# A change to a kernel

A Trainium2 kernel in raw Bass. Each change is traced through the code before it is run; then its result is given, and at the end why.

## The inputs

From the reference program:

~~~python
D_MODEL = 1024
BATCH = 1
SEQ = 256
DEPTH = 2
HEAD_DIM = 64
A_HEADS = 4
IDX_HEADS = 8
IDX_DIM = 64
DSA_TOPK_MAX = 256
DSA_IDX_SCALE = (IDX_HEADS ** -0.5) * (IDX_DIM ** -0.5)
B_HEADS = 4
MOBA_BLOCK = 256
MOBA_TOPK = 3
MOBA_Q_CHUNK = 64
C_HEADS = 8
Q_BLOCK = 128
D_FF = 2816
ROPE_THETA = 10000.0
RMS_EPS = 1e-6
A_WIDTH = A_HEADS * HEAD_DIM
B_WIDTH = B_HEADS * HEAD_DIM
C_WIDTH = C_HEADS * HEAD_DIM
MIX_WIDTH = A_WIDTH + B_WIDTH + C_WIDTH
IN_SIZES = (A_WIDTH, HEAD_DIM, HEAD_DIM, IDX_HEADS * IDX_DIM, IDX_DIM, IDX_HEADS,
            B_WIDTH, B_WIDTH, B_WIDTH,
            C_WIDTH, C_WIDTH, C_WIDTH, C_HEADS, C_WIDTH)
IN_WIDTH = sum(IN_SIZES)
POOL_WIDTH = 512
POOL_WINDOWS = (2, 4, 8, 16)
POOL_GROUPS = len(POOL_WINDOWS)
POOL_GROUP_DIM = POOL_WIDTH // POOL_GROUPS
GLA_HEADS = 4
GLA_DK = 64
GLA_DV = 128
GLA_KEY_WIDTH = GLA_HEADS * GLA_DK
GLA_VAL_WIDTH = GLA_HEADS * GLA_DV
GLA_GATE_RANK = 16
GLA_GATE_TAU = 16.0
GLA_CHUNK = 64
MLA_HEADS = 8
def setup_inputs(seed=0):
    out = dict(first_inputs(seed))
    for name, value in second_inputs(seed + 1).items():
        if name != "x":
            out[name + "_2"] = value
    return out
def setup_inputs(seed=0):
    import zlib
    import numpy as np
    out = dict(_drawn_inputs(seed))
    spreads = {}
    factors = {'a_q_norm': 3.562,
     'a_k_norm': 3.149,
     'b_q_norm': 3.802,
     'b_k_norm': 4.117,
     'c_q_norm': 3.568,
     'c_k_norm': 3.326,
     'norm_post_mix_2': 2.733,
     'norm_post_ffn_2': 3.663,
     'pool_scale_2': 3.296,
     'gla_norm_2': 5.078,
     'mla_q_norm_2': 8.0,
     'mla_kv_norm_2': 8.0}
    for name, (base, spread) in spreads.items():
        noise = np.random.default_rng([zlib.crc32(name.encode()), seed]).standard_normal(out[name].shape)
        drawn = base * np.exp(spread * noise) if base else spread * noise
        out[name] = __import__('jax').numpy.asarray(drawn.astype(out[name].dtype))
    for name, factor in factors.items():
        out[name] = (out[name] * factor).astype(out[name].dtype)
    return out
~~~

## The kernel

This version passes the check below. Parts that the changes do not touch are left out, as marked.

~~~python
from contextlib import ExitStack
import math
import numpy as np
import concourse.bass as bass
from concourse import mybir
F32 = mybir.dt.float32
F32R = mybir.dt.float32r
BF16 = mybir.dt.bfloat16
I32 = mybir.dt.int32
U32 = mybir.dt.uint32
ALU = mybir.AluOpType
ACT = mybir.ActivationFunctionType
AX_X = mybir.AxisListType.X
P = 128
SEQ, D, DEPTH = 256, 1024, 2
TT = SEQ // P
KC = D // P
F = 2816
STEPS = F // 256
EPS = 1e-6
NEG = -1e30
RING = 3
STATS_FFN, STATS_MIX = 6, 0
# ... lines 24 to 34 left out
def column_parts(widths):
    out, c0 = [], 0
    for n in widths:
        out += [(c0, n, k, kc) for k, kc in ([(0, 8)] if n <= 256 else [(0, 4), (4, 4)])]
# ... lines 39 to 42 left out
def groups_of(parts):
    cols = sorted({c for c, *_ in parts})
    return [(cols.index(c), k + kc == 8) for c, _, k, kc in parts]
# ... lines 46 to 92 left out
def ffn_parts(gate, gate0, up, up0, down, l):
    out = []
    for j in range(STEPS):
        out += [(gate, l, 0, KC, gate0 + 256 * j, 256), (up, l, 0, KC, up0 + 256 * j, 256)]
    for q in range(KC // 2):
        out += [(down, l, k * P, kc, 256 * q, 256) for k, kc in ((0, 8), (8, 8), (16, 6))]
    return out
def program_parts():
    parts, stages = [], []
    for l in range(DEPTH):
        for tag in ("f1", "mix", "f2"):
            stages.append((tag, l, len(parts)))
            if tag == "mix":
                parts += [("w_in", l, k * P, kc, c, n) for c, n, k, kc in WIN1]
                parts += [("w_out", l, k * P, kc, c, n) for c, n, k, kc in WOUT1]
# ... lines 108 to 110 left out
    for l in range(DEPTH):
        stages.append(("mix2", l, len(parts)))
        parts += [("w_in_2", l, k * P, kc, c, n) for c, n, k, kc in WIN2]
# ... lines 114 to 117 left out
        parts += [("w_o_2", l, k * P, kc, c, n) for c, n, k, kc in WO2]
# ... lines 119 to 121 left out
PARTS, STAGES = program_parts()
NP_ = len(PARTS)
MIXERS = ("mix", "mix2")
FFN_BEFORE = [sum(t not in MIXERS for t, _, _ in STAGES[:s]) for s in range(len(STAGES))]
MIXERS_BEFORE = [s - FFN_BEFORE[s] for s in range(len(STAGES))]
POSTS_BEFORE = [sum(t in ("mix2", "ff2") for t, _, _ in STAGES[:r]) for r in range(len(STAGES))]
H_BEFORE = [KC * r - 4 * sum(t == "mix2" for t, _, _ in STAGES[:r]) + 4 * sum(t == "ff2" for t, _, _ in STAGES[:r]) for r in range(len(STAGES))]
CHUNKS = [sum({"mix": 7, "mix2": 6}.get(t, 4) for t, _, _ in STAGES[:s]) for s in range(len(STAGES))]
SQUARES = [KC + KC * s + KC * POSTS_BEFORE[s] for s in range(len(STAGES))]
# ... lines 131 to 136 left out
def build(nc, w, out):
    with ExitStack() as ctx:
# ... lines 139 to 151 left out
        rows = sb("rows", [P, TT, D])
# ... lines 153 to 156 left out
        stat = sb("stat", [P, 212])
# ... lines 158 to 164 left out
        ps = ctx.enter_context(nc.psum_tensor("ps", [P, 8, 512], F32))
# ... lines 166 to 174 left out
        def sem(name):
            return ctx.enter_context(nc.semaphore(name))
        raw_in = [sem(f"raw_in{i}") for i in range(RING)]
        high_ready, low_ready, part_used = sem("high_ready"), sem("low_ready"), sem("part_used")
        const_in, tables_in, gains_in, setup_done = sem("const_in"), sem("tables_in"), sem("gains_in"), sem("setup_done")
        x_in = [sem(f"x_in{i}") for i in range(2)]
        small1_in, small2_in, pos_in = sem("small1_in"), sem("small2_in"), sem("pos_in")
# ... lines 182 to 189 stand in the diff
        pT_before = [0, 1, 3, 4, 6, 7, 9, 10, 12]
        S = {n: sem(n) for n in (
            "post_mean", "post_root", "turn_done", "thi_ready", "tlo_ready", "rows_ready", "gmean", "groot",
            "proj_ready", "normed", "rope_ready", "cqk_ready", "qkT_done", "qkT_ready",
            "idx_done", "relu_ready", "idx_used", "mask_ready", "absz_ready", "ln_ready", "logf_ready",
            "cum_done", "aug_ready", "scores_done", "max_ready", "exp_ready", "pT_done", "pT_ready", "o_done",
            "o_ready", "poolT_done", "poolT_ready", "poolY_done", "poolY_ready", "a1T_done", "a1T_ready",
# ... lines 197 to 203 left out
        def view(buf, i):
            _, _, _, kc, _, n = PARTS[i]
            return buf[:, i % RING, 0:kc * n].rearrange("p (k n) -> p k n", k=kc)
# ... lines 207 to 213 left out
        def split_lo(dve, i):
            if i >= NP_:
                return
            dve.wait_ge(high_ready, i + 1)
            s, n = i % RING, n_of(i)
            nc.vector.tensor_tensor(w_lo[:, s, 0:n], raw[:, s, 0:n], w_hi[:, s, 0:n].bitcast(F32),
                                    ALU.subtract).then_inc(low_ready, 1)
        def wait_chunk(engine, s, c):
            tag, _, i0 = STAGES[s]
# ... lines 223 to 227 left out
            elif tag == "mix2":
# ... lines 229 to 232 left out
            elif c % 2:
                engine.wait_ge(part_used, i0 + 2 * STEPS + 3 * (c // 2) + 3)
# ... lines 235 to 246 left out
        def region(a, shape):
# ... lines 248 to 251 left out
            elif len(shape) == 3:
                v = v.rearrange("p (a b c) -> p a b c", a=shape[0], b=shape[1])
            return v
        acc, row_b = region(18464, (SEQ,)), region(18720, (SEQ,))
        gained = region(11264, (KC, SEQ))
# ... lines 257 to 270 left out
        gates = region(5472, (TT, 3 * D))
# ... lines 272 to 281 left out
        q_decT, k_invT = (ffn_tmp[:, 512 * x:512 * x + 512].rearrange("p (a b) -> p a b", a=2) for x in range(2))
        state = region(12640, (2, 3, P))
        qf = proj2[:, :, 0:768]
        k_full = proj2[:, :, 768:1536]
        v2 = proj2[:, :, 1536:2048]
        mla_qT, mla_kT = region(15712, (8, SEQ)), region(11616, (8, SEQ))
        mla_o = ffn_tmp[:, 0:1024].rearrange("p (t n) -> p t n", t=TT)
# ... lines 289 to 295 stand in the diff
        w_idx = stat[:, 192:208].rearrange("p (t n) -> p t n", t=TT)
        def head_gain(l):
            return small1[:, l, 0:384].rearrange("p (a b) -> p a b", a=6)
        def neg_max(b):
            return stat[:, 144 + 8 * (b % 4):148 + 8 * (b % 4)]
        def row_sum(b):
            return stat[:, 148 + 8 * (b % 4):152 + 8 * (b % 4)]
# ... lines 303 to 351 left out
        QK_UNITS = [((12, 13), ("cqk_ready", 1), 0), ((14, 15), ("cqk_ready", 1), 1), ((3, 4), ("rope_ready", 1), 2),
# ... lines 353 to 358 left out
        def _(sp):
# ... lines 360 to 362 left out
            for i in range(NP_):
# ... lines 364 to 366 left out
                for tag, l, i0 in STAGES:
# ... lines 368 to 370 left out
            for q in range(KC // 2):
                sp.wait_ge(out_ready, q + 1)
# ... lines 373 to 378 left out
        def matmul_pair(bank, w_h, w_l, hl, start, stop):
            nc.tensor.matmul(ps[:, bank, :], w_h, hl.rearrange("p x n -> p (x n)"), start=start, stop=False, skip_group_check=True)
            return nc.tensor.matmul(ps[:, bank, 0:SEQ], w_l, hl[:, 0, :], start=False, stop=stop, skip_group_check=True)
        @block.tensor
        def _(pe):
            due = Due()
            def part_ready(i):
                pe.wait_ge(low_ready, i + 1)
            def stats_sum(bank):
                pe.wait_ge(acc_ready, due("acc_ready"))
                for t in range(TT):
                    m = nc.tensor.matmul(ps[:, bank, t:t + 1], acc[:, t * P:(t + 1) * P], ones_col[:, 0:1], start=True,
                                         stop=True, skip_group_check=True)
                m.then_inc(sum_done, 1)
            def to_rows(bank, col):
                for t in range(TT):
                    m = nc.tensor.matmul(ps[:, bank, SEQ + t * P:SEQ + (t + 1) * P], col[:, t:t + 1].to_broadcast([P, P]), ident,
                                         start=True, stop=True, skip_group_check=True)
                m.then_inc(bcast_done, 1)
            def ffn(i0, post_norm):
                x0 = due("xlo_ready", KC) - KC
                u0 = due("up_free", 2 * STEPS) - 2 * STEPS
                h0 = due("hidlo_ready", STEPS) - STEPS
                for p in range(2 * STEPS):
                    i = i0 + p
                    part_ready(i)
                    if p >= 3:
                        pe.wait_ge(up_free, u0 + p - 2)
# ... lines 407 to 422 stand in the diff
                for q in range(KC // 2):
                    if q == 1:
                        pe.wait_ge(up_free, u0 + 2 * STEPS)
                    for n, (k0, kc) in enumerate(((0, 8), (8, 8), (16, 6))):
                        i = i0 + 2 * STEPS + 3 * q + n
                        part_ready(i)
                        hi, lo = view(w_hi, i), view(w_lo, i)
                        for c in range(2):
                            for k in range(kc):
                                if q == 0 and c == 0 and (k0 + k) % 2 == 0:
                                    pe.wait_ge(hidlo_ready, h0 + (k0 + k) // 2 + 1)
                                m = matmul_pair(down_bank(2 * q + c), hi[:, k, c * P:(c + 1) * P], lo[:, k, c * P:(c + 1) * P],
                                                hid_hl[:, k0 + k, :, :], k0 + k == 0, k0 + k == FF - 1)
                            if n == 2 and c == 0:
                                m.then_inc(chunk_done, 1)
# ... lines 438 to 445 stand in the diff
                    pe.wait_ge(*ready[t])
                    for c in range(n):
                        m = nc.tensor.transpose(ps[:, bank + c // 2, (c % 2) * SEQ + t * P:(c % 2) * SEQ + (t + 1) * P],
                                                src[:, t, o + c * P:o + (c + 1) * P], ident)
                        if t == TT - 1 and (c % 2 == 1 or c == n - 1):
                            m.then_inc(S["turn_done"], 1)
            def whole_x(c):
# ... lines 453 to 455 left out
            def project(i, banks, chunks, o=0, opens=True, closes=True, free=None, ready=None, x=whole_x, between=None):
                part_ready(i)
                if free is not None:
                    pe.wait_ge(*free)
                n_all = PARTS[i][5]
                hi, lo = view(w_hi, i), view(w_lo, i)
                for t in range(TT):
                    if t == 1 and between is not None:
                        between()
                    for c0 in range(0, n_all, 512):
                        n = min(512, n_all - c0)
                        for c in range(chunks):
                            if t == 0 and c0 == 0 and ready is not None and ready(o + c) is not None:
                                pe.wait_ge(*ready(o + c))
                            a_hi, a_lo = x(o + c)
                            m = matmul3(banks(t, c0, n), a_hi[:, t * P:(t + 1) * P], a_lo[:, t * P:(t + 1) * P], hi[:, c, c0:c0 + n], lo[:, c, c0:c0 + n],
                                        opens and c == 0, closes and c == chunks - 1)
                m.then_inc(part_used, 1)
            def pair_bank(m):
                return lambda t, c0, n: ps[:, 4 + 2 * (m % 2) + t, 0:n]
            def project_group(i0, parts, m, x0):
                (g, last), (_, _, c, kc) = groups_of(parts)[m], parts[m]
# ... lines 478 to 487 stand in the diff
                part_ready(i)
                hi, lo = view(w_hi, i), view(w_lo, i)
                last = m == 3 or parts is WO2 and m == 2
                for n in range(n_all // P):
                    c = c0 // P + n
                    if n in held:
                        pe.wait_ge(*held[n])
                    if last and c >= 4:
                        pe.wait_ge(read[0], read[1] + c - 3)
                    for k in range(kc):
                        if n == 0 and ready is not None and k % 2 == 0:
                            pe.wait_ge(S["tlo_ready"], ready + k // 2 + 1)
# ... lines 500 to 503 left out
                        mm = nc.tensor.matmul(mixer_out(c), hs[1], mk[:, 0, :], start=False, stop=last and k == kc - 1, skip_group_check=True)
                    if last and n < n_all // P - 1:
                        mm.then_inc(chunk_done, 1)
                mm.then_inc(part_used, 1)
            def attend(mdue, batches, early=None):
                nb = len(batches)
                for i in range(nb + 2):
                    if i < nb:
# ... lines 512 to 514 left out
                        for pair in ((0, 1), (2, 3)):
                            for k in pair:
                                q, key = b["main"][k]
                                nc.tensor.matmul(score_bank(i, k, b["nk"]), q, key, start=True, stop=False, skip_group_check=True)
                            for k in pair:
# ... lines 520 to 545 left out
            def mixer1(s, i0):
                mdue = Due()
                pe.wait_ge(tables_in, 16)
                pe.wait_ge(sets_clear, MIXERS_BEFORE[s])
                x0 = due("xlo_ready", KC) - KC
                due("root_ready")
                def qk_turn(u):
                    blks, ready, bank = QK_UNITS[u]
                    pe.wait_ge(S[ready[0]], ready[1])
                    for x, bl in enumerate(blks):
                        for t in range(TT):
                            tr = nc.tensor.transpose(ps[:, bank, x * SEQ + t * P:x * SEQ + (t + 1) * P], row_block(bl, t), ident)
# ... lines 558 to 568 left out
                def scores(i):
# ... lines 570 to 572 left out
                    for pair in ((0, 1), (2, 3)):
                        for k in pair:
                            q, key = b["main"][k]
                            nc.tensor.matmul(score_bank(0, k, b["nk"]), q, key, start=True, stop=False, skip_group_check=True)
                        for k in pair:
# ... lines 578 to 606 left out
                def after_part(m):
# ... lines 608 to 654 left out
                    if m == 14:
# ... lines 656 to 662 left out
                        turn([(S["gated"], 1), (S["gated"], 2)], 4, mixed, o=4 * P, bank=4)
                for m in range(len(WIN1)):
                    project_group(i0, WIN1, m, x0)
# ... lines 666 to 672 left out
                turn([(S["o_ready"], 6)] * 2, 2, mixed, bank=3)
# ... lines 674 to 679 left out
                turn([(S["o_ready"], 8)] * 2, 2, mixed, o=2 * P, bank=3)
                project_out(i0 + 15, WOUT1, 3, 3, read=(h_ready, H_BEFORE[s]))
            def mixer2(s, l, i0):
                mdue = Due()
                pe.wait_ge(tables_in, 16)
                pe.wait_ge(sets_clear, MIXERS_BEFORE[s])
                x0 = due("xlo_ready", KC) - KC
                due("root_ready")
# ... lines 688 to 713 left out
                def gla_sums():
# ... lines 715 to 721 left out
                    for pair in range(2):
                        for t in range(TT):
                            m = nc.tensor.matmul(ps[:, 0, pair * 4 + t * 2:pair * 4 + t * 2 + 2], la[:, t, pair * P:(pair + 1) * P],
                                                 cst("chunk_of"), start=True, stop=True, skip_group_check=True)
                    m.then_inc(S["cums_done"], 1)
                def gla_turn():
                    pe.wait_ge(S["decayed_ready"], 3)
                    pe.wait_ge(S["exps_ready"], 4)
                    for x, src in enumerate((q_dec, k_inv)):
                        for pair in range(2):
                            for t in range(TT):
                                m = nc.tensor.transpose(ps[:, 1 + x, pair * SEQ + t * P:pair * SEQ + (t + 1) * P],
                                                        src[:, t, pair * P:(pair + 1) * P], ident)
# ... lines 735 to 779 left out
                for m in range(len(WIN2)):
                    project_group(i0, WIN2, m, x0)
# ... lines 782 to 786 left out
                for m in range(2):
                    project(k + m, pair_bank(m), 4, x=branch_x, ready=lambda c: None if c % 2 else (S["branch_lo"], c // 2 + 1), free=(S["proj_ready"], 11 + m))
                pe.wait_ge(S["tlo_ready"], 3)
                for m in range(2):
                    project(k + 2 + m, pair_bank(m), 3, free=(S["branch_used"], m + 1))
                project(k + 4, lambda t, c0, n: ps[:, 2 * t + c0 // 512, 0:n], 2, 3)
                pe.wait_ge(S["branch_lo"], 3)
                project(k + 5, pair_bank(0), 4, x=branch_x, free=(S["up_ready"], 2))
# ... lines 795 to 805 left out
                project(k + 6, pair_bank(1), 4, x=branch_x, free=(S["up_ready"], 4))
# ... lines 807 to 816 left out
                project(k + 7, pair_bank(0), 4, 4, ready=lambda c: None if c % 2 else (S["tlo_ready"], 4 + (c - 4) // 2))
                project(k + 8, pair_bank(1), 4, 4, between=turn_first)
                k += 9
                project_out(k, WO2, 0, 5, held={2: (S["branch_used"], 6)})
                turn([(S["branch_used"], 6)] * 2, 4, merged, o=4 * P, bank=2)
                project_out(k, WO2, 1)
                project_out(k, WO2, 2, 7)
                project_out(k, WO2, 3, read=(gained_ready, KC * POSTS_BEFORE[s]))
                stats_sum(STATS_MIX)
                pe.wait_ge(root_ready, due("root_ready"))
                to_rows(STATS_MIX, post)
            pe.wait_ge(const_in, 16)
            pe.wait_ge(setup_done, 2)
            for s, (tag, l, i0) in enumerate(STAGES):
                if tag == "mix":
                    mixer1(s, i0)
                elif tag == "mix2":
# ... lines 834 to 837 left out
        def _(act):
            due = Due()
            def next_x(s, c, wait=True):
                if wait:
                    act.wait_ge(h_ready, due("h_ready"))
# ... lines 843 to 845 left out
            def post_gain(s, c, src):
                nc.scalar.activation(gained[:, c, :], src, ACT.Copy, scale=gains[:, POST_GAIN[s], c:c + 1]).then_inc(gained_ready, 1)
            def turned_hi(mdue, n, gain, dst, o=0, bank=0):
                for c in range(n):
                    if c % 2 == 0:
                        act.wait_ge(S["turn_done"], mdue("turn_done"))
                    m = nc.scalar.activation(dst[:, o + c, 0, :], ps[:, bank + c // 2, (c % 2) * SEQ:(c % 2 + 1) * SEQ], ACT.Copy,
# ... lines 853 to 855 left out
            def after_post(s):
                if s + 1 == len(STAGES):
# ... lines 858 to 862 left out
            def ffn(s, i0, post_norm):
                due("root_ready")
                for p in range(2 * STEPS):
                    split_hi(act, i0 + p + 3)
                    if p % 2 == 0:
                        act.wait_ge(scaled_ready, due("scaled_ready"))
                        nc.scalar.activation(g_tmp, g_tmp, ACT.Silu).then_inc(silu_ready, 1)
                    else:
                        act.wait_ge(hid_ready, due("hid_ready"))
# ... lines 872 to 876 left out
                for q in range(KC // 2):
                    split_hi(act, i0 + 2 * STEPS + 3 * q + 3)
                    split_hi(act, i0 + 2 * STEPS + 3 * q + 4)
                    for c in (2 * q, 2 * q + 1):
                        if post_norm:
                            act.wait_ge(h_ready, due("h_ready"))
                            square(gained[:, c, :], c)
# ... lines 884 to 887 left out
                    if q < KC // 2 - 1:
                        split_hi(act, i0 + 2 * STEPS + 3 * q + 5)
                        if post_norm:
                            for c in (2 * q, 2 * q + 1):
                                post_gain(s, c, gained[:, c, :])
                if post_norm:
                    for c in (KC - 2, KC - 1):
                        post_gain(s, c, gained[:, c, :])
                    due("root_ready")
# ... lines 897 to 900 left out
                split_hi(act, i0 + 2 * STEPS + 14)
# ... lines 902 to 911 left out
            def evacuate(i0, parts, m, dst, kinds, dst2=None):
                (g, last), (c0, n, _, _) = groups_of(parts)[m], parts[m]
                if not last:
                    return
                act.wait_ge(part_used, i0 + m + 1)
                if g == 0:
                    act.wait_ge(root_ready, due("root_ready"))
                for a, b, func in kinds:
# ... lines 920 to 922 left out
                    for t in range(TT):
                        d = dst2[:, t, a - GATES:b - GATES] if dst2 is not None and a >= GATES else dst[:, t, a:b]
                        e = nc.scalar.activation(d, ps[:, 4 + 2 * (g % 2) + t, a - c0:b - c0], func, scale=rstd[:, t:t + 1])
                e.then_inc(S["proj_ready"], 1)
            def mixer1(s, l, i0):
# ... lines 928 to 930 left out
                act.wait_ge(sets_clear, MIXERS_BEFORE[s])
# ... lines 932 to 936 left out
                def qk_copy(u):
                    blks, _, bank = QK_UNITS[u]
# ... lines 939 to 941 left out
                    if blks[0] >= 12:
                        x = blks[0] // 16
                        e = nc.scalar.activation(dst, ps[:, bank, 0:n], ACT.Copy, scale=c_gain[:, x:x + 1])
                    else:
                        e = nc.scalar.copy(dst, ps[:, bank, 0:n])
# ... lines 947 to 967 left out
                def after_part(m):
# ... lines 969 to 1014 left out
                    if m == 14:
# ... lines 1016 to 1022 left out
                        turned_hi(mdue, 4, ones_col, m_hl, o=4, bank=4)
# ... lines 1024 to 1034 left out
                turned_hi(mdue, 2, ones_col, m_hl, bank=3)
# ... lines 1036 to 1038 left out
                turned_hi(mdue, 2, ones_col, m_hl, o=2, bank=3)
# ... lines 1040 to 1044 left out
            def mixer2(s, l, i0):
# ... lines 1046 to 1048 left out
                act.wait_ge(sets_clear, MIXERS_BEFORE[s])
# ... lines 1050 to 1123 left out
                turned_hi(mdue, 4, ones_col, m_hl, o=4, bank=2)
# ... lines 1125 to 1132 left out
                due("root_ready")
# ... lines 1134 to 1153 left out
            for s, (tag, l, i0) in enumerate(STAGES):
                if tag == "mix":
                    mixer1(s, l, i0)
                elif tag == "mix2":
# ... lines 1158 to 1161 left out
        def _(dve):
            due = Due()
            chain = [0]
            def step(ins):
                chain[0] += 1
                ins.then_inc(dve_step, 1)
                dve.wait_ge(dve_step, chain[0])
            def inverse_root(mdue, dst, sums_, n):
                nc.vector.tensor_scalar(dst, sums_, 1 / n, EPS, ALU.mult, ALU.add).then_inc(S["gmean"], 1)
                dve.wait_ge(S["groot"], mdue("groot"))
            def next_x_lo(s, c):
                dve.wait_ge(xhi_ready, due("xhi_ready"))
                nc.vector.scalar_tensor_tensor(x_lo(c), h[:, c, :], gains[:, s, c:c + 1], x_hi(c).bitcast(F32), ALU.mult,
                                               ALU.subtract).then_inc(xlo_ready, 1)
            def add_square(c):
                dve.wait_ge(sq_ready, due("sq_ready"))
                if c == 0:
                    return
                m = nc.vector.tensor_tensor(acc, squares[:, 0, :] if c == 1 else acc, squares[:, c, :], ALU.add)
                if c == KC - 1:
                    m.then_inc(acc_ready, 1)
                else:
                    step(m)
# ... lines 1185 to 1216 stand in the diff
                if not last:
                    next_x_lo(s + 1, KC - 2)
                    next_x_lo(s + 1, KC - 1)
                    for c in range(KC):
                        add_square(c)
            def turned_lo(mdue, n, gain, dst, o=0, bank=0):
                for c in range(n):
                    if c % 2 == 0:
                        dve.wait_ge(S["thi_ready"], mdue("thi_ready"))
                    m = nc.vector.scalar_tensor_tensor(dst[:, o + c, 1, :], ps[:, bank + c // 2, (c % 2) * SEQ:(c % 2 + 1) * SEQ],
# ... lines 1227 to 1229 left out
            def ffn(s, i0, post_norm_):
                def both(dst, p):
                    dve.wait_ge(part_used, i0 + p + 1)
                    b = pair_banks(p)
                    taken = STEPS * FFN_BEFORE[s] + p // 2
                    if taken and p % 2 == 0:
                        dve.wait_ge(hid_ready, taken)
                    elif taken:
                        dve.wait_ge(hidlo_ready, taken)
                    return nc.vector.tensor_reduce(dst.rearrange("p (f n) -> p f n", f=2), ps[:, b:b + 2, :].rearrange("p b (x n) -> p b n x", x=2),
                                                   AX_X, ALU.add).then_inc(up_free, 1)
                def scaled_gate(j):
                    dve.wait_ge(up_free, 2 * STEPS * FFN_BEFORE[s] + 2 * j + 1)
                    g2 = g_tmp.rearrange("p (f n) -> p f n", f=2)
                    nc.vector.tensor_tensor(g2, g2, row_b.unsqueeze(1).to_broadcast([P, 2, SEQ]), ALU.mult).then_inc(scaled_ready, 1)
                def hidden(j):
                    dve.wait_ge(up_free, 2 * STEPS * FFN_BEFORE[s] + 2 * j + 2)
                    dve.wait_ge(silu_ready, due("silu_ready"))
                    nc.vector.tensor_tensor(u_tmp, g_tmp, u_tmp, ALU.mult).then_inc(hid_ready, 1)
                def hidden_lo(j):
                    dve.wait_ge(hidhi_ready, due("hidhi_ready"))
# ... lines 1251 to 1253 left out
                token_roots(STATS_FFN)
                due("root_ready")
                split_lo(dve, i0 + 3)
                both(u_tmp, 1)
                row_factor(STATS_FFN)
                scaled_gate(0)
                split_lo(dve, i0 + 4)
                hidden(0)
                for j in range(1, STEPS):
# ... lines 1263 to 1265 left out
                    split_lo(dve, i0 + 2 * j + 3)
                    both(u_tmp, 2 * j + 1)
                    hidden(j)
                    split_lo(dve, i0 + 2 * j + 4)
                    if s == 0 and j == 1:
                        rope2_angles()
# ... lines 1272 to 1278 stand in the diff
                        wait_chunk(dve, s, c)
                        m = nc.vector.tensor_reduce(t, ps[:, b, :].rearrange("p (x n) -> p n x", x=2), AX_X, ALU.add)
                        if post_norm_:
                            m.then_inc(h_ready, 1)
                            if c >= 2:
                                add_square(c - 2)
                            continue
# ... lines 1286 to 1292 stand in the diff
                                add_square(c - 1)
                                add_square(c)
# ... lines 1295 to 1302 stand in the diff
            def attend(batches):
                nb = len(batches)
                for i in range(nb + 2):
                    if i < nb:
                        b = batches[i]
                        dve.wait_ge(S["scores_done"], i + 1)
                        mx = neg_max(i)
# ... lines 1310 to 1316 left out
                    if i >= 2:
# ... lines 1318 to 1323 left out
                        m = nc.vector.tensor_tensor(dst, o, r_inv.unsqueeze(2).to_broadcast([P, 4, 64]), ALU.mult)
                        m.then_inc(S["o_ready"], 1)
            def mixer1(s, l, i0):
# ... lines 1327 to 1329 left out
                dve.wait_ge(sets_clear, MIXERS_BEFORE[s])
                token_roots(STATS_MIX)
                due("root_ready")
                def head_means(heads_):
                    n = 2 * heads_
                    dve.wait_ge(S["gsq_ready"], mdue("gsq_ready", 2))
                    step(nc.vector.tensor_reduce(group_ss[:, 0:n], ffn_tmp[:, 0:64 * n].rearrange("p (h n) -> p h n", n=64), AX_X, ALU.add))
                    nc.vector.tensor_scalar(group_rs[:, 0:n], group_ss[:, 0:n], 1 / 64, EPS, ALU.mult, ALU.add).then_inc(S["gmean"], 1)
                def scale_heads(x, heads_):
                    dve.wait_ge(S["groot"], mdue("groot"))
                    for t in range(TT):
                        xt = x[:, t, :].rearrange("p (h n) -> p h n", n=64)
                        m = nc.vector.tensor_tensor(xt, xt, group_rs[:, t * heads_:(t + 1) * heads_].unsqueeze(2).to_broadcast([P, heads_, 64]),
                                                    ALU.mult)
                    return m
                def gain_heads(x, first, n, g):
                    for t in range(TT):
                        src = x[:, t, 64 * first:64 * (first + n)].rearrange("p (h n) -> p h n", n=64)
                        m = nc.vector.tensor_tensor(src, src, head_gain(l)[:, g:g + 1, :].to_broadcast([P, n, 64]), ALU.mult)
                    m.then_inc(S["normed"], 1)
                negmask = cst("negmask")
                def add_index(u):
# ... lines 1352 to 1354 left out
                    for x, hd in enumerate(hds):
                        base_ = negmask[:, SEQ - nk:SEQ] if (u % 4, x) == (0, 0) else score[:, qt, 0:nk]
                        ins = nc.vector.scalar_tensor_tensor(score[:, qt, 0:nk], relu_r[:, u % 2, x, 0:nk], w_idx[:, qt, hd:hd + 1],
                                                             base_, ALU.mult, ALU.add)
# ... lines 1359 to 1383 left out
                def weighed(i):
# ... lines 1385 to 1388 left out
                    nc.vector.tensor_tensor(b["out"].rearrange("p (a b) -> p a b", a=4), ps[:, 2, 0:256].rearrange("p (a b) -> p a b", a=4),
                                            r_inv.unsqueeze(2).to_broadcast([P, 4, 64]), ALU.mult).then_inc(S["o_ready"], 1)
                def after_part(m):
                    lo = lambda: split_lo(dve, i0 + m + 3)
# ... lines 1393 to 1396 left out
                    elif m == 5:
                        head_means(5)
                        nc.vector.tensor_scalar(w_idx, proj[:, :, I_W:I_W + 8], IDX_SCALE, None, ALU.mult)
                        for t in range(TT):
                            z = nc.vector.tensor_tensor(z_f[:, t, :], proj[:, t, C_F:C_F + 8], small1[:, l, 384:392], ALU.add)
# ... lines 1402 to 1407 left out
                    elif m == 6:
# ... lines 1409 to 1413 left out
                    elif m == 7:
# ... lines 1415 to 1417 left out
                    elif m == 8:
# ... lines 1419 to 1421 left out
                    elif m == 9:
# ... lines 1423 to 1427 left out
                    elif m >= 10:
# ... lines 1429 to 1434 left out
                        if m == 14:
# ... lines 1436 to 1440 left out
                            turned_lo(mdue, 4, ones_col, m_hl, o=4, bank=4)
# ... lines 1442 to 1454 left out
                split_lo(dve, i0 + 18)
                turned_lo(mdue, 2, ones_col, m_hl, bank=3)
# ... lines 1457 to 1459 left out
                split_lo(dve, i0 + 19)
                turned_p(7)
                weighed(7)
                turned_lo(mdue, 2, ones_col, m_hl, o=2, bank=3)
                split_lo(dve, i0 + 20)
                due("sq_ready", KC)
                for c in range(KC):
                    wait_chunk(dve, s, c)
                    nc.vector.tensor_tensor(h[:, c, :], h[:, c, :], mixer_out(c), ALU.add).then_inc(h_ready, 1)
                    if c:
                        next_x_lo(s + 1, c - 1)
                next_x_lo(s + 1, KC - 1)
                split_lo(dve, i0 + 21)
            def mixer2(s, l, i0):
# ... lines 1474 to 1476 left out
                dve.wait_ge(sets_clear, MIXERS_BEFORE[s])
                token_roots(STATS_MIX)
                due("root_ready")
                step(nc.vector.memset(attm, 0.0))
                def mla_norm():
                    sq = ffn_tmp[:, 0:1024].rearrange("p (t n) -> p t n", t=TT)
                    for c0, n, col in ((M_CQ, 384, 0), (M_CKV, 256, 2)):
                        x = proj2[:, :, c0:c0 + n]
                        step(nc.vector.tensor_tensor(sq[:, :, 0:n], x, x, ALU.mult))
                        step(nc.vector.tensor_reduce(group_ss[:, col:col + 2], sq[:, :, 0:n], AX_X, ALU.add))
# ... lines 1487 to 1491 left out
                def log_decay():
                    dve.wait_ge(S["gz_done"], 1)
                    for t in range(TT):
                        m = nc.vector.tensor_tensor(la[:, t, :], ps[:, 1, t * 256:(t + 1) * 256], b_gla, ALU.add)
# ... lines 1496 to 1506 left out
                def gla_mask_states():
                    dve.wait_ge(S["att_done"], 1)
                    mask = cst("chunk_upto").bitcast(U32).unsqueeze(1).to_broadcast([P, 4, P])
# ... lines 1510 to 1513 left out
                    for n in range(3):
                        for pair in range(2):
                            kv = ps[:, 2 + n % 2, pair * SEQ + (n // 2) * P:pair * SEQ + (n // 2 + 1) * P]
                            if n == 0:
                                m = nc.vector.tensor_copy(state[:, pair, 0, :], kv)
                            else:
                                m = nc.vector.scalar_tensor_tensor(state[:, pair, n, :], state[:, pair, n - 1, :],
                                                                   decay[:, pair, n:n + 1], kv, ALU.mult, ALU.add)
                            m.then_inc(S["state_ready"], 1)
                        dve.wait_ge(S["state_ready"], 2 * n + 2)
                def gla_norm_rows():
# ... lines 1525 to 1532 left out
                    step(nc.vector.tensor_reduce(group_ss[:, 0:8], ffn_tmp[:, 0:1024].rearrange("p (h n) -> p h n", n=P), AX_X, ALU.add))
                    inverse_root(mdue, group_rs[:, 0:8], group_ss[:, 0:8], P)
                    step(nc.vector.tensor_tensor(flat, flat, group_rs[:, 0:8].unsqueeze(2).to_broadcast([P, 8, P]), ALU.mult))
# ... lines 1536 to 1543 left out
                for m in range(len(WIN2)):
                    split_lo(dve, i0 + m + 3)
# ... lines 1546 to 1548 left out
                def branch(m, g, i):
                    dve.wait_ge(part_used, i + 1)
                    y = ps[:, 4 + 2 * (m % 2):6 + 2 * (m % 2), :]
                    gate = gates[:, :, g * D + 512 * m:g * D + 512 * (m + 1)]
# ... lines 1553 to 1555 left out
                    else:
                        step(nc.vector.tensor_tensor(gate, gate, y, ALU.mult))
                        nc.vector.tensor_tensor(dst, dst, gate, ALU.add).then_inc(S["branch_used"], 1)
                rows_lo(2, x_hl[:, 5:7, 1, :], x_hl[:, 5:7, 0, :], pyT[:, 2:4, :]).then_inc(S["branch_lo"], 1)
                turned_lo(mdue, 5, mla_gain, x_hl)
                for m in range(2):
                    branch(m, 0, i0 + 23 + m)
                    split_lo(dve, i0 + 26 + m)
                rows_lo(3, b_hl[:, :, 1, :], b_hl[:, :, 0, :], gyT[:, 0:2, :])
                rows_lo(4, x_hl[:, 5:7, 1, :], x_hl[:, 5:7, 0, :], gyT[:, 2:4, :]).then_inc(S["branch_lo"], 1)
                for m in range(3):
                    split_lo(dve, i0 + 28 + m)
                for m in range(2):
                    branch(m, 1, i0 + 28 + m)
                    if m == 0:
                        split_lo(dve, i0 + 31)
                attend(batches2())
                turned_lo(mdue, 4, ones_col, x_hl, o=4)
                split_lo(dve, i0 + 32)
                branch(0, 2, i0 + 30)
                turned_lo(mdue, 4, ones_col, m_hl)
                branch(1, 2, i0 + 31)
                split_lo(dve, i0 + 33)
                split_lo(dve, i0 + 34)
# ... lines 1580 to 1587 stand in the diff
                step(nc.vector.tensor_copy(pos_f[:, :], pos_i[:, :]))
                for t in range(TT):
                    step(nc.vector.tensor_scalar(ang[:, t, :], cst("freq"), pos_f[:, t:t + 1], None, ALU.mult))
                two_pi = 2 * math.pi
                c1 = 6.28125
                c2 = round((two_pi - c1) * 2 ** 20) / 2 ** 20
                c3 = two_pi - c1 - c2
                for x, quarter in enumerate((0.0, 0.25)):
                    r = rope2_ang[:, x]
                    step(nc.vector.tensor_scalar(turns, ang[:, :, :], 1 / two_pi, quarter, ALU.mult, ALU.add))
                    step(nc.vector.tensor_scalar(turns, turns, 12582912.0, None, ALU.add))
                    step(nc.vector.tensor_scalar(turns, turns, -12582912.0, None, ALU.add))
                    step(nc.vector.scalar_tensor_tensor(r, turns, -c1, ang[:, :, :], ALU.mult, ALU.add))
                    step(nc.vector.scalar_tensor_tensor(r, turns, -c2, r, ALU.mult, ALU.add))
                    step(nc.vector.scalar_tensor_tensor(r, turns, -c3, r, ALU.mult, ALU.add))
                    step(nc.vector.tensor_scalar(r, r, math.pi / 2 * (x == 1), 3.1415925, ALU.add, ALU.min))
# ... lines 1604 to 1607 left out
            for half in range(2):
                dve.wait_ge(x_in[half], 16)
                for c in range(4 * half, 4 * half + 4):
                    next_x_lo(0, c)
            split_lo(dve, 0)
            split_lo(dve, 1)
            for c in range(KC):
                add_square(c)
            split_lo(dve, 2)
            for s, (tag, l, i0) in enumerate(STAGES):
                if tag == "mix":
                    mixer1(s, l, i0)
                elif tag == "mix2":
# ... lines 1621 to 1624 left out
        def _(pool):
            due = Due()
            chain = [0]
            def step(ins):
                chain[0] += 1
                ins.then_inc(pool_step, 1)
                pool.wait_ge(pool_step, chain[0])
            def rotate(src, heads_, half, cos, sin, dst, ta, tb):
# ... lines 1633 to 1635 left out
                c = cos.unsqueeze(1).unsqueeze(1).to_broadcast([P, heads_, 2, half])
                s = sin.unsqueeze(1).unsqueeze(1).to_broadcast([P, heads_, 2, half])
# ... lines 1638 to 1640 left out
                step(nc.gpsimd.tensor_tensor(dst[:, :, 1, :], a[:, :, 1, :], b[:, :, 0, :], ALU.add))
            def token_roots(v):
                pool.wait_ge(mean_ready, due("mean_ready"))
                nc.gpsimd.tensor_tensor(v, v, cst("minus_half").to_broadcast([P, v.shape[1]]), ALU.pow).then_inc(root_ready, 1)
            def group_roots(mdue, v):
                pool.wait_ge(S["gmean"], mdue("gmean"))
                nc.gpsimd.tensor_tensor(v, v, cst("minus_half").to_broadcast([P, v.shape[1]]), ALU.pow).then_inc(S["groot"], 1)
# ... lines 1648 to 1652 left out
            for s, (tag, l, i0) in enumerate(STAGES):
                token_roots(rstd)
                if s and STAGES[s - 1][0] in ("mix", "mix2"):
                    pool.wait_ge(hidlo_ready, STEPS * FFN_BEFORE[s] + 3)
                    pool.sem_clear(range(mixer_sems[0].num, mixer_sems[-1].num + 1))
                    pool.sem_inc(sets_clear, 1)
                mdue = Due()
                if tag == "mix":
# ... lines 1661 to 1680 left out
                    for c in range(KC):
                        pool.wait_ge(sq_ready, SQUARES[s] + c + 1)
                        if c:
                            m = nc.gpsimd.tensor_tensor(acc, squares[:, 0, :] if c == 1 else acc, squares[:, c, :], ALU.add)
# ... lines 1685 to 1688 left out
                if tag == "mix2":
# ... lines 1690 to 1698 left out
                    for t in range(TT):
                        q = qf[:, t, :].rearrange("p (h n) -> p h n", n=96)[:, :, 64:96].rearrange("p h (x n) -> p h x n", x=2)
                        rotate(q, 8, 16, rope2[:, 1, t, :], rope2[:, 0, t, :], q, rope_c, rope_d)
                    nc.gpsimd.memset(pool_pad[:, :], 0.0).then_inc(S["rope_ready"], 1)
                    pool.wait_ge(S["up_ready"], 8)
                    for t in range(TT):
                        nc.gpsimd.tensor_copy(k_full[:, t, :].rearrange("p (h n) -> p h n", n=96)[:, :, 64:96],
# ... lines 1706 to 1711 stand in the diff
    a = {k: np.asarray(v) for k, v in inputs.items()}
    a["w_in"] = a["w_in"][:, :, MIX1_FROM]
    parts = np.zeros((NP_, P, PART), np.float32)
    for i, (name, l, r0, kc, c0, n) in enumerate(PARTS):
        t = a[name][l, r0:r0 + kc * P, c0:c0 + n]
        parts[i, :, 0:kc * n] = t.reshape(kc, P, n).transpose(1, 0, 2).reshape(P, kc * n)
    small1 = np.zeros((P, DEPTH, SMALL1_W), np.float32)
# ... lines 1719 to 1734 left out
def kernel(**inputs):
# ... lines 1736 to 1746 left out
    return np.ascontiguousarray(r.results[0]["out_h"].transpose(1, 0, 2).reshape(D, SEQ).T)[None]
~~~

## The check

Each version is built for the chip and then run in the instruction-level simulator with its race detector on. The run must end, and the outputs must be finite and agree with the reference within bounds. A version can fail by a data race, a semaphore race, a deadlock, NaN or inf, wrong values, a read of memory that it has not written, or a refusal by the build. The simulator fills memory that was never written with NaN and refuses most reads of bytes that still belong to an earlier tile. The race detector takes semaphore waits and drains, with what follows from them, as order. Queue order serves between TensorE's matmuls and transposes, except in the row-tile case below; on another engine it does not order a compute instruction's write after an earlier compute instruction's read, whatever the distance. It also counts as data races, when nothing orders them, two engines on one PSUM bank and 32-partition quadrant, reads included; two matmuls from different row tiles of one tiling mode into one bank and quadrant; and two Pool instructions in which different Q7 cores both read or both write the same 16 partitions, the cores being counted from each operand's start partition. A wait on an engine's compute instruction covers its earlier compute instructions. Most reads of SBUF or PSUM bytes last written under another tensor's name are refused, padding included.

## Change 1, to the kernel above

~~~diff
--- before.py
+++ after.py
@@ -182,8 +182,8 @@
         ang_set, sin_set, dve_step, pool_step = sem("ang_set"), sem("sin_set"), sem("dve_step"), sem("pool_step")
         chunk_done, h_ready, xhi_ready, xlo_ready = sem("chunk_done"), sem("h_ready"), sem("xhi_ready"), sem("xlo_ready")
         sq_ready, acc_ready, sum_done, mean_ready = sem("sq_ready"), sem("acc_ready"), sem("sum_done"), sem("mean_ready")
-        root_ready, factor_ready, bcast_done = sem("root_ready"), sem("factor_ready"), sem("bcast_done")
-        gained_ready, sets_clear = sem("gained_ready"), sem("sets_clear")
+        root_ready, bcast_done = sem("root_ready"), sem("bcast_done")
+        gained_ready, normed_ready, sets_clear = sem("gained_ready"), sem("normed_ready"), sem("sets_clear")
         up_free, scaled_ready, silu_ready, hid_ready = sem("up_free"), sem("scaled_ready"), sem("silu_ready"), sem("hid_ready")
         hidhi_ready, hidlo_ready = sem("hidhi_ready"), sem("hidlo_ready")
         out_ready, out_done = sem("out_ready"), sem("out_done")
@@ -289,7 +289,7 @@
         rope_c, rope_d = region(17760, (256,)), region(18016, (256,))
         b_gla, w_a2, w_pool = small2[:, 0:256], small2[0:16, 256:512], small2[:, 512:1024]
         pool_scale, gla_gain, mla_gain = small2[:, 1024:1028], small2[:, 1028:1032], small2[:, 1032:1037]
-        sums, rstd_sq, rstd, post = stat[:, 0:2], stat[:, 2:4], stat[:, 4:6], stat[:, 6:8]
+        eps_ms, rstd, post = stat[:, 2:4], stat[:, 4:6], stat[:, 6:8]
         group_ss, group_rs = stat[:, 8:44], stat[:, 44:80]
         z_f, z_abs, z_ln = (stat[:, 80 + 16 * i:96 + 16 * i].rearrange("p (t n) -> p t n", t=TT) for i in range(3))
         top8 = stat[:, 184:192]
@@ -407,16 +407,15 @@
                     hi, lo = view(w_hi, i), view(w_lo, i)
                     order = [(c, f) for f in range(2) for c in range(KC)]
                     if p == 0:
-                        pe.wait_ge(xlo_ready, x0 + 6)
                         order = [(c, f) for c in range(KC) for f in range(2)]
                     for c, f in order:
-                        if p == 0 and c >= 6 and f == 0:
+                        if p == 1 and (c, f) == (0, 1):
+                            stats_sum(STATS_FFN)
+                        if p == 0 and f == 0:
                             pe.wait_ge(xlo_ready, x0 + c + 1)
                         m = matmul_pair(pair_banks(p) + f, hi[:, c, f * P:(f + 1) * P], lo[:, c, f * P:(f + 1) * P],
                                         x_hl[:, c, :, :], c == 0, c == KC - 1)
                     m.then_inc(part_used, 1)
-                    if p == 0:
-                        stats_sum(STATS_FFN)
                     if p == 1:
                         pe.wait_ge(root_ready, due("root_ready"))
                         to_rows(STATS_FFN, rstd)
@@ -438,8 +437,7 @@
                         m.then_inc(part_used, 1)
                 if post_norm:
                     stats_sum(STATS_FFN)
-                    due("root_ready")
-                    pe.wait_ge(factor_ready, due("factor_ready"))
+                    pe.wait_ge(root_ready, due("root_ready"))
                     to_rows(STATS_FFN, post)
             def turn(ready, n, src, o=0, bank=0):
                 for t in range(TT):
@@ -478,10 +476,8 @@
                 free = (S["proj_ready"], g - 1) if g >= 2 and c == 0 else None
                 ready = None
                 if g == 0:
-                    ready = lambda k: (xlo_ready, x0 + max(6, k + 1))
-                project(i0 + m, pair_bank(g), kc, c, c == 0, last, free, ready)
-                if m == 0:
-                    stats_sum(STATS_MIX)
+                    ready = lambda k: (xlo_ready, x0 + k + 1)
+                project(i0 + m, pair_bank(g), kc, c, c == 0, last, free, ready, between=(lambda: stats_sum(STATS_MIX)) if m == 1 else None)
             def project_out(i0, parts, m, ready=None, read=None, held={}):
                 i = i0 + m
                 c0, n_all, k0, kc = parts[m]
@@ -1185,32 +1181,27 @@
             def token_roots(bank):
                 dve.wait_ge(sum_done, due("sum_done"))
                 nc.vector.tensor_scalar(rstd, ps[:, bank, 0:TT], 1 / D, EPS, ALU.mult, ALU.add).then_inc(mean_ready, 1)
+                step(nc.vector.tensor_scalar(eps_ms, ps[:, bank, 0:TT], EPS / D, EPS * EPS, ALU.mult, ALU.add))
             def row_factor(bank):
                 dve.wait_ge(bcast_done, due("bcast_done"))
                 step(nc.vector.tensor_copy(row_b, ps[:, bank, SEQ:2 * SEQ]))
-            def post_norm(s, bank, scaled, added=0):
+            def post_norm(s, bank, scaled, part, added=0):
                 for c in range(added, KC):
                     add_square(c)
-                if scaled:
-                    step(nc.vector.tensor_tensor(rstd_sq, rstd, rstd, ALU.mult))
                 dve.wait_ge(sum_done, due("sum_done"))
                 if scaled:
-                    step(nc.vector.tensor_tensor(sums, ps[:, bank, 0:TT], rstd_sq, ALU.mult))
-                    nc.vector.tensor_scalar(post, sums, 1 / D, EPS, ALU.mult, ALU.add).then_inc(mean_ready, 1)
-                    dve.wait_ge(root_ready, due("root_ready"))
-                    nc.vector.tensor_tensor(post, post, rstd, ALU.mult).then_inc(factor_ready, 1)
+                    nc.vector.scalar_tensor_tensor(post, ps[:, bank, 0:TT], 1 / D, eps_ms, ALU.mult, ALU.add).then_inc(mean_ready, 1)
                 else:
                     nc.vector.tensor_scalar(post, ps[:, bank, 0:TT], 1 / D, EPS, ALU.mult, ALU.add).then_inc(mean_ready, 1)
-                    due("root_ready")
+                due("root_ready")
+                split_lo(dve, part)
                 row_factor(bank)
                 last = s + 1 == len(STAGES)
                 for q in range(KC // 2):
                     pair = gained[:, 2 * q:2 * q + 2, :]
                     for _ in range(2):
                         dve.wait_ge(gained_ready, due("gained_ready"))
-                    step(nc.vector.tensor_tensor(pair, pair, row_b.unsqueeze(1).to_broadcast([P, 2, SEQ]), ALU.mult))
-                    nc.vector.tensor_tensor(h[:, 2 * q:2 * q + 2, :], h[:, 2 * q:2 * q + 2, :], pair,
-                                            ALU.add).then_inc(out_ready if last else h_ready, 1)
+                    nc.vector.tensor_tensor(pair, pair, row_b.unsqueeze(1).to_broadcast([P, 2, SEQ]), ALU.mult).then_inc(normed_ready, 1)
                     if q and not last:
                         next_x_lo(s + 1, 2 * q - 2)
                         next_x_lo(s + 1, 2 * q - 1)
@@ -1272,7 +1263,8 @@
                 hidden_lo(STEPS - 1)
                 for q in range(KC // 2):
                     split_lo(dve, i0 + 2 * STEPS + 3 * q + 3)
-                    split_lo(dve, i0 + 2 * STEPS + 3 * q + 4)
+                    if q < KC // 2 - 1:
+                        split_lo(dve, i0 + 2 * STEPS + 3 * q + 4)
                     for c in (2 * q, 2 * q + 1):
                         b = down_bank(c)
                         t = gained[:, c, :]
@@ -1286,7 +1278,9 @@
                         step(m)
                         step(nc.vector.scalar_tensor_tensor(t, t, 0.5, row_b, ALU.mult, ALU.mult))
                         nc.vector.tensor_tensor(h[:, c, :], h[:, c, :], t, ALU.add).then_inc(h_ready, 1)
-                        if c % 2:
+                        if c >= KC - 2:
+                            next_x_lo(s + 1, c)
+                        elif c % 2:
                             next_x_lo(s + 1, c - 1)
                             next_x_lo(s + 1, c)
                             if c < KC - 1:
@@ -1295,8 +1289,9 @@
                     if q < KC // 2 - 1:
                         split_lo(dve, i0 + 2 * STEPS + 3 * q + 5)
                 if post_norm_:
-                    post_norm(s, STATS_FFN, True, KC - 2)
+                    post_norm(s, STATS_FFN, True, i0 + 2 * STEPS + 13, KC - 2)
                 else:
+                    split_lo(dve, i0 + 2 * STEPS + 13)
                     add_square(KC - 2)
                     add_square(KC - 1)
                 split_lo(dve, i0 + 2 * STEPS + 14)
@@ -1580,8 +1575,7 @@
                 turned_lo(mdue, 4, ones_col, m_hl, o=4, bank=2)
                 split_lo(dve, i0 + 35)
                 split_lo(dve, i0 + 36)
-                post_norm(s, STATS_MIX, False)
-                split_lo(dve, i0 + 37)
+                post_norm(s, STATS_MIX, False, i0 + 37)
                 split_lo(dve, i0 + 38)
             def rope2_angles():
                 dve.wait_ge(pos_in, 16)
@@ -1706,6 +1700,11 @@
                                               proj2[:, t, M_KR:M_KR + 32].unsqueeze(1).to_broadcast([P, 8, 32])).then_inc(S["kfull_ready"], 1)
                 if tag in ("mix2", "ff2"):
                     token_roots(post)
+                    for q in range(KC // 2):
+                        pool.wait_ge(normed_ready, due("normed_ready"))
+                        pair = h[:, 2 * q:2 * q + 2, :]
+                        nc.gpsimd.tensor_tensor(pair, pair, gained[:, 2 * q:2 * q + 2, :],
+                                                ALU.add).then_inc(out_ready if s + 1 == len(STAGES) else h_ready, 1)
 def lay_out(inputs):
     def of_features(a):
         return a.reshape(KC, P).T
~~~

### Trace

1. Hunks in order.
 - Semaphores: `factor_ready` goes and `normed_ready` comes.
 - `stat`: names `sums` (columns 0:2) and `rstd_sq` (2:4) go, and `eps_ms` takes 2:4.
 - PE `ffn`: `stats_sum(STATS_FFN)` moves from after p = 0 into p = 1, before (c, f) = (0, 1). The p = 0 waits on `xlo_ready` become one per c.
 - PE post norm: waits on `root_ready` in place of `factor_ready`.
 - PE `project_group`: waits x0 + k + 1, and `stats_sum(STATS_MIX)` moves between t = 0 and t = 1 of m = 1.
 - DVE `token_roots`: a second read of `ps[:, bank, 0:TT]` into `eps_ms`.
 - DVE `post_norm`: new formula, `split_lo(dve, part)` inside, the h addition removed, `normed_ready` incremented.
 - DVE ffn: the split of part 2*STEPS+13 is later, and `next_x_lo` of chunks 6 and 7 is one at a time.
 - DVE mixer2: part 37 is passed to `post_norm`.
 - Pool: after `token_roots(post)`, four additions into h.

2. Arithmetic of the new factor. The old one was rstd / sqrt(rstd² S/D + EPS), which equals 1 / sqrt(S/D + EPS/rstd²). Since 1/rstd² = ms + EPS, the extra term is EPS*ms + EPS². `eps_ms` is sum * EPS/D + EPS*EPS, exactly that. Pool raises `post` to -1/2 and PE broadcasts it. The values agree.

3. Operands. `scalar_tensor_tensor(post, ps[...], 1 / D, eps_ms, ...)` has one PSUM tensor and one SBUF tensor, within the limit of one PSUM tensor input that the Trainium skill's PSUM page gives. Pool's new operands, `h` and `gained`, are SBUF tensors. `eps_ms` is written with `step` in `token_roots`, long before `post_norm` reads it in ff2. Legal and written.

4. Does DVE read h before Pool has added? For q = 1, DVE calls `next_x_lo(s + 1, 0)`, which waits on `xhi_ready`. ACT raises that after its `h_ready` wait, and Pool's addition raises `h_ready`. Pool q = 0 needs `normed_ready` at 1, already issued by DVE. Hence no cycle, and h is ordered through ACT.

5. Counts of `h_ready`. mix2 gives 4 (Pool). ff2 gives 8 from DVE's reductions and 4 from Pool, 12 in all. `H_BEFORE` subtracts 4 for mix2 and adds 4 for ff2, so it matches. Can DVE's and Pool's increments mix? Pool's first in ff2 follows `normed_ready`, after all 8 of DVE's. DVE's next increments follow `xhi_ready` of chunk 7, which follows ACT's wait on Pool's fourth. They stay apart. At the last stage `out_ready` receives 4, as SP's `q + 1` expects.

6. Reuse of `gained` and `row_b`. The multiply has no `step` now and reads `row_b`. The next write of `row_b` comes after DVE passed `xhi_ready` for chunk 7, which implies Pool's fourth addition and so `normed_ready` of q = 3. Pool's read of `gained` is covered by the same chain.

7. Ring and splits. An ffn has 22 + 12 = 34 parts, so i0 + 2*STEPS + 13 is part 1 of the next stage. Its split comes before `row_factor`, while PE is at `to_rows(post)`, which does not need it. Part 0 of the next stage (offset 12) is split earlier, at q = 3. In the branch without post norm the split follows `next_x_lo` of 7. PE needs only part 0 and those x chunks for p = 0. No cycle shows.

8. Moved statistics, ffn. In p = 1 the order is f = 0, c = 0..7, then f = 1. At (0, 1) PE waits on `acc_ready`, writes bank 6 columns 0 and 1, and increments `sum_done`. Then eight more c steps, `part_used`, `pe.wait_ge(root_ready, due("root_ready"))`, `to_rows(STATS_FFN, rstd)`. The last writes bank 6 columns 256 to 511 over all 128 partitions.

9. Who reads bank 6 at that time? DVE `token_roots(6)`: waits `sum_done`; instruction A reads bank 6 into `rstd` and increments `mean_ready`; instruction B, `step(nc.vector.tensor_scalar(eps_ms, ps[:, bank, 0:TT], ...))`, reads bank 6 and increments only `dve_step`. Pool waits `mean_ready`, which covers A alone, then increments `root_ready`. PE's wait therefore covers A and Pool's power, not B.

10. Does another PE wait cover B? For s = 0, i0 = 0: `part_ready(1)` needs `low_ready` 2, raised during setup before B. The `up_free` wait begins at p >= 3. `part_ready(3)` depends on `split_lo(dve, i0 + 3)`, after B, but PE reaches it only after `to_rows`. The `acc_ready` wait inside `stats_sum` precedes `sum_done`, so it precedes B. Nothing printed between `part_used` of p = 1 and `to_rows` waits on DVE. B's read of bank 6 and the write of `to_rows` into bank 6 are unordered. The columns differ (0:2 against 256:512), but the bank and all four quadrants are the same, and the Trainium skill's PSUM page says disjoint columns of one bank and quadrant still collide and that guarding must be by bank and quadrant.

11. Could DVE's queue order help? B is issued after A, and a wait on A covers A and earlier ones, not B. The `step` wait after B holds DVE only. The pair stays open.

12. The mixer case. B reads bank 0, and PE's later writes there sit behind waits on projections and `ready` values, partly in omitted lines. It need not be decided, since the ffn case arises in the first stage.

13. Weighing. Counts, formula, h ordering and part splits close. The one open pair is DVE's `eps_ms` read against PE's `to_rows` write on bank 6, in every ffn stage and first in stage 0. It rests on the missing semaphore edge, not on timing. Forecast: the race detector reports a PSUM bank conflict between DVE and PE.

Verdict before the run: it fails with a data race (chance of passing: 6 in 100).

### Result

The version failed with a data race.

~~~text
PsumBankConflict: PSUM bank conflict (core 0): PE WRITE(ps) and the earlier DVE READ(ps) both use PSUM bank 6, partitions 0-31, and nothing orders them: the earlier instruction is DVE instruction #21 and engine PE is only synchronized with DVE instructions through #20.
Prior Instruction I-14325 : DVE TensorScalarPtr out=[dt.float32@stat_set+2:[[212, 128], [1, 2]]] in=[dt.float32@ps_set+3072:[[4096, 128], [1, 2]], 0.0000000009765625, 0.000000000001] op0=AluOpType.mult reverse0=False op1=AluOpType.add reverse1=False apply_transpose=False is_tensor_scalar_addr=False is_scalar_tensor_tensor=False is_tensor_tensor_scan=False negate_second_output=False  update:S[dve_step]++1
Current Instruction I-775 :  PE Matmult wait:S[root_ready]>=1 out=[dt.float32@ps_set+3328:[[4096, 128], [1, 128]]] in=[dt.float32@const_set:[[2725, 128], [1, 128]], dt.float32@stat_set+4:[[212, 128], [0, 128]]] start_tensor_calc=True stop_tensor_calc=True tile_size=(128, 128) tile_position=(0, 0) 
~~~

## Trying a fix

Steps 9 and 10 found it: PE, synchronized through DVE #20 (the `rstd` read), writes bank 6 unordered with #21 (`eps_ms`). `mean_ready` can be made to cover both reads; putting `rstd` last in `token_roots` does so for both statistics banks without another semaphore.

~~~diff
--- before.py
+++ after.py
@@ -1181,6 +1181,6 @@
             def token_roots(bank):
                 dve.wait_ge(sum_done, due("sum_done"))
+                step(nc.vector.tensor_scalar(eps_ms, ps[:, bank, 0:TT], EPS / D, EPS * EPS, ALU.mult, ALU.add))
                 nc.vector.tensor_scalar(rstd, ps[:, bank, 0:TT], 1 / D, EPS, ALU.mult, ALU.add).then_inc(mean_ready, 1)
-                step(nc.vector.tensor_scalar(eps_ms, ps[:, bank, 0:TT], EPS / D, EPS * EPS, ALU.mult, ALU.add))
             def row_factor(bank):
                 dve.wait_ge(bcast_done, due("bcast_done"))
~~~

Pool's wait on `mean_ready` now covers both DVE reads, and PE inherits that through `root_ready` before `to_rows`. No count changes, and `step` waits only on DVE's own instruction, so no cycle appears. The remaining risk is a second fault hidden behind the first, likely in the earlier `xlo_ready` waits against omitted bank assignments or in Pool's additions to `h`. The printed chains close, so a pass is more likely than not. Chance of passing: 79 in 100.

The patched version passed the check.

The run confirms that the patched version is free of the reported conflict and of any other that the check sees; the patched version was not run on a chip. The patch cures the fault with the `step` that already stood there, moved ahead of the signal. It gives up only the possible overlap of the `eps_ms` read with Pool's power, and nothing else of the change. No run tested the other hunks alone.

## Why change 1 failed

The deciding rule comes from the check and from the Trainium skill's PSUM page: order between engines is owed per bank and quadrant, and disjoint columns do not help. Before the change `token_roots` had one PSUM read, and that read carried `mean_ready`.

On the chip an overlap would raise `PSUM_COLLISION` and could corrupt the read, by the same page. PE first finishes the remaining f = 1 matmuls and waits for Pool, so the short DVE read has likely ended by then; not run.

The trace in hindsight. The forecast before the first run was right. Steps 9 and 10 decided it, and they hold; the message places the fault in the first ffn stage. The patched version keeps the formula, the `split_lo` order and the Pool additions, so the conclusions of steps 2 to 7 agree with its pass in the simulator. Step 12 left the mixer case open, because some of its lines are left out and the ffn case was enough; the patch puts both reads before the signal there too. The message names bank 6 only; that PE's next write to bank 0 follows the signal, as the try assumes for both statistics banks, rests partly on left-out lines. Steps 4 to 6 leaned on ACT's part of the chain, some of whose lines are left out.

To carry over. When a second access to a PSUM bank is added beside one that signals completion, check that the increment sits on the later of the two, or that some other wait covers the added access, before another engine reads or writes any column of that bank and quadrant.
